# A change to a kernel

A Trainium2 kernel in raw Bass. Each change is traced through the code before it is run; then its result is given, and at the end why.

## The inputs

From the reference program:

~~~python
D_MODEL = 1024
BATCH = 1
SEQ = 512
DEPTH = 2
A_HEADS = 8
A_HEAD_DIM = 64
A_V_DIM = 2 * A_HEAD_DIM
A_WIDTH = A_HEADS * A_V_DIM
B_HEADS = 8
B_QK_DIM = 64
B_V_DIM = 128
B_WIDTH = B_HEADS * B_V_DIM
CONV_WIDTH = 4
CHUNK = 64
Q_BLOCK = 128
ROPE_THETA = 10000.0
EPS = 1e-6
NEG_INIT = -1e30
SPLITS = (
    A_HEADS * 2 * A_HEAD_DIM,
    A_HEADS * 2 * A_HEAD_DIM,
    A_WIDTH,
    A_WIDTH,
    2 * B_HEADS * B_QK_DIM,
    B_WIDTH,
    B_HEADS,
    B_HEADS,
    B_WIDTH,
    B_WIDTH,
    D_MODEL,
    D_MODEL,
)
D_IN = sum(SPLITS)
RET_HEADS = 4
RET_QK_DIM = 128
RET_V_DIM = 256
RET_CHUNK = 128
SB_HEADS = 8
SB_HEAD_DIM = 128
SB_BLOCK = 128
D_FF = 4 * D_MODEL
ROPE_BASE = 10000.0
NORM_EPS = 1e-6
GN_EPS = 1e-5
RET_QK = RET_HEADS * RET_QK_DIM
RET_V = RET_HEADS * RET_V_DIM
SB_W = SB_HEADS * SB_HEAD_DIM
IN_SIZES = (RET_QK, RET_QK, RET_V, RET_V, SB_W, SB_W, SB_W, D_MODEL, D_MODEL)
D_IN_2 = RET_QK * 2 + RET_V * 2 + SB_W * 3 + D_MODEL * 2
def setup_inputs(seed=0):
    out = dict(first_inputs(seed))
    for name, value in second_inputs(seed + 1).items():
        if name != "x":
            out[name + "_2"] = value
    return out
def setup_inputs(seed=0):
    import zlib
    import numpy as np
    out = dict(_drawn_inputs(seed))
    spreads = {}
    factors = {'q_norm_g': 6.205,
     'k_norm_g': 5.398,
     'attn_norm_g': 3.233,
     'conv_b': 5.672,
     'igate_b': 64.0,
     'mlstm_norm_g': 7.953,
     'g_mix_2': 2.984,
     'g_final_2': 7.397,
     'g_mlp_2': 3.921}
    for name, (base, spread) in spreads.items():
        noise = np.random.default_rng([zlib.crc32(name.encode()), seed]).standard_normal(out[name].shape)
        drawn = base * np.exp(spread * noise) if base else spread * noise
        out[name] = __import__('jax').numpy.asarray(drawn.astype(out[name].dtype))
    for name, factor in factors.items():
        out[name] = (out[name] * factor).astype(out[name].dtype)
    return out
~~~

## The kernel

This version passes the check below. Parts that the changes do not touch are left out, as marked.

~~~python
import math
from contextlib import ExitStack, contextmanager
import numpy as np
import concourse.bass as bass
from concourse import mybir
F32 = mybir.dt.float32
F32R = mybir.dt.float32r
BF16 = mybir.dt.bfloat16
I32 = mybir.dt.int32
ACT = mybir.ActivationFunctionType
ALU = mybir.AluOpType
AX_X = mybir.AxisListType.X
P = 128
D = 1024
S = 512
DEPTH = 2
KT = D // P
TB = S // P
EPS = 1e-6
GN_EPS = 1e-5
BIG_NEG = -1e30
A_HEADS, A_DH, A_DV = 8, 64, 128
B_HEADS, B_DK, B_DV = 8, 64, 128
AQ, AK, AV, AZ, BQK, BV, BO, BZ, GA1, GB1 = (KT * i for i in range(10))
GATES = 6 * D
R_HEADS, R_DK, R_DV = 4, 128, 256
S_HEADS, S_DH = 8, 128
QR, KR, VR, GR, QS, KS, VS, GA2, GB2 = 0, 4, 8, 16, 24, 32, 40, 48, 56
QOFF = [0, 128, 384, 768]
SOFF = [0, 512, 1024, 896]
# ... lines 31 to 50 left out
def constant_arrays():
# ... lines 52 to 54 left out
    c[:, C_MQ:C_MQ + P] = np.where(i[None, :] <= i[:, None], 0.0, BIG_NEG)
    key_major = np.where(i[:, None] <= i[None, :], 0.0, BIG_NEG)
    c[:, C_MS:C_MS + TB * P] = np.tile(key_major, (1, TB))
    c[:, C_MX:C_MX + P] = np.where(i[:, None] < i[None, :], 0.0, BIG_NEG)
# ... lines 59 to 61 left out
    c[:, C_INVF] = 10000.0 ** (-2.0 * (i % 32) / A_DH)
# ... lines 63 to 84 left out
class Place:
# ... lines 86 to 88 left out
    def loop(self, turns, **per):
# ... lines 90 to 94 left out
        for k in set(self.n) | set(per):
            grew = self.n.get(k, 0) - start.get(k, 0)
            assert grew == per.get(k, 0), f"one turn adds {grew} to {k}, not {per.get(k, 0)}"
            self.n[k] = start.get(k, 0) + turns * per.get(k, 0)
    def add(self, name, k=1):
        self.n[name] = self.n.get(name, 0) + k
        return k
    def at(self, name, more=0, div=1, times=1):
        v = (self.n.get(name, 0) + more) // div * times
        for reg, per in self.terms:
            k = per.get(name, 0)
            assert k % div == 0, (name, k, div)
            if k:
                v = reg * (k // div * times) + v
        return v
# ... lines 110 to 119 left out
PANELS_L2 = PANELS_R + PANELS_C + PANELS_D + 2 * (PANELS_UP + PANELS_DOWN)
PE_MISC_L1 = 50
PE_MISC_L2 = 20
ACT_L1 = 133
ACT_A = 8
# ... lines 125 to 132 stand in the diff
class Region:
    def __init__(self, nc, start, end):
        self.nc, self.cursor, self.end = nc, start, end
    def put(self, name, shape, dt=F32):
        size = int(np.prod(shape[1:])) * (2 if dt == BF16 else 4)
        buf = self.nc.alloc_sbuf_tensor_at(name, shape, dt, offset=self.cursor)
        self.cursor += (size + 31) // 32 * 32
        assert self.cursor <= self.end, (name, self.cursor - self.end)
        return buf
class Memory:
    def __init__(self, nc, ctx):
# ... lines 144 to 153 left out
        place = Region(nc, o_x, o_h)
        self.x = place.put("x", [P, TB, D])
        place = Region(nc, o_h, o_a)
        self.h_hi = place.put("h_hi", kts, F32R)
        self.h_lo = place.put("h_lo", kts, F32R)
        place = Region(nc, o_a, o_b)
        self.a_hi = place.put("a_hi", kts, F32R)
        self.a_lo = place.put("a_lo", kts, F32R)
        place = Region(nc, o_b, o_w)
        self.b_hi = place.put("b_hi", kts, F32R)
        self.b_lo = place.put("b_lo", kts, F32R)
        place = Region(nc, o_w, o_u)
        self.raw = place.put("raw", kw)
        self.w_hi = place.put("w_hi", kw, F32R)
        place = Region(nc, o_w, o_u)
        self.w_lo = place.put("w_lo", kw, F32R)
        place = Region(nc, o_u, o_rest)
        self.u_hi = place.put("u_hi", kts, F32R)
        self.u_lo = place.put("u_lo", kts, F32R)
        place = Region(nc, o_rest, nc.sbuf_top)
# ... lines 174 to 178 left out
        self.ident_b = place.put("ident_b", [P, P], BF16)
        self.mq_b = place.put("mq_b", [P, P], BF16)
# ... lines 181 to 184 left out
        self.sm = place.put("sm", [P, 96])
# ... lines 186 to 189 left out
        place = Region(nc, end, nc.sbuf_top)
# ... lines 191 to 193 left out
        place = Region(nc, at_cos, nc.sbuf_top)
# ... lines 195 to 198 left out
        place = Region(nc, at_cos, nc.sbuf_top)
        self.negg_lo = place.put("negg_lo", [8, S], F32R)
        place = Region(nc, at_cos, nc.sbuf_top)
        self.sig_a = place.put("sig_a", [P, S])
        self.sig_b = place.put("sig_b", [P, S])
        place = Region(nc, at_cos, nc.sbuf_top)
        self.sp = place.put("sp", [P, TRI])
        self.stk_lo = place.put("stk_lo", [P, S], F32R)
        place = Region(nc, at_cos, nc.sbuf_top)
        self.sp_lo = place.put("sp_lo", [P, TRI], F32R)
        place = Region(nc, o_u, o_rest)
        self.xn = place.put("xn", [P, TB, D])
        place = Region(nc, o_h, o_a)
        self.junk = place.put("junk", [P, TB, 512])
        self.g_fin = place.put("g_fin", [P, D])
        place = Region(nc, o_a, o_b)
        self.cst = place.put("cst", [P, CST])
        place = Region(nc, o_b, o_w)
# ... lines 217 to 222 left out
        place = Region(nc, o_b, o_w)
# ... lines 224 to 226 left out
        self.lqk = place.put("lqk", [P, 4, A_DH])
        self.lqp = place.put("lqp", [P, 2, A_DH])
# ... lines 229 to 235 left out
        self.p0 = place.put("p0", [P, TRI])
        self.p1 = place.put("p1", [P, TRI])
        self.sqh_q = place.put("sqh_q", [P, S], F32R)
        self.sqh_k = place.put("sqh_k", [P, S], F32R)
        place = Region(nc, o_u, o_rest)
# ... lines 241 to 249 left out
        self.sz = place.put("sz", [P, S])
        self.o_sb = place.put("o_sb", [P, TB, A_DV])
        self.o_sq = place.put("o_sq", [P, TB, A_DV])
        self.q_hi = place.put("q_hi", [P, S], F32R)
# ... lines 254 to 259 stand in the diff
        self.sgq = place.put("sgq", [P, S])
        self.sgk = place.put("sgk", [P, S])
        self.vTb = place.put("vTb", [P, S])
        self.va0 = place.put("va0", [P, TB, B_DV + 4])
        self.va1 = place.put("va1", [P, TB, B_DV + 4])
# ... lines 265 to 270 left out
        place = Region(nc, o_u, o_rest)
# ... lines 272 to 289 left out
        place = Region(nc, o_u + 4 * S * 4, o_rest)
        self.ro = place.put("ro", [P, TB, R_DV])
        place = Region(nc, o_u + 8 * S * 4, o_rest)
        self.sp_hi = place.put("sp_hi", [P, TRI], F32R)
        place = Region(nc, o_a, o_w)
        self.up_hi = place.put("up_hi", [P, 16, S], F32R)
        self.up_lo = place.put("up_lo", [P, 16, S], F32R)
        place = Region(nc, o_u, o_rest)
# ... lines 298 to 301 left out
        place = Region(nc, o_u + 2 * S * 4, o_rest)
        self.sql_q = place.put("sql_q", [P, S], F32R)
        self.sql_k = place.put("sql_k", [P, S], F32R)
        place = Region(nc, o_u, o_rest)
# ... lines 306 to 309 left out
        place = Region(nc, o_u + 4 * S * 4, o_rest)
        self.rq_lo = place.put("rq_lo", [P, S], F32R)
        self.rk_lo = place.put("rk_lo", [P, S], F32R)
        self.rq_hi = place.put("rq_hi", [P, S], F32R)
        self.rk_hi = place.put("rk_hi", [P, S], F32R)
        self.va = [self.va0, self.va1]
        self.rvT, self.rg = [self.rvT0, self.rvT1], [self.rg0, self.rg1]
        self.m, self.mm = [self.m0, self.m1], [self.mm0, self.mm1]
# ... lines 318 to 324 stand in the diff
rs_done rw_ready rv_ready rpv_done ro_ready roT_done branch_a branch_b u_ready const_in masks_ready up_ready
act_step x_done gain_in rms_ready h_hi_ready prm_in rstd_ready max_ready o_rstd_ready f_in row_ln_ready
rows_m_ready bsig_ready pcol_ready e_ready b_rstd_ready gate_ready og_ready ln_ready sA_ready sB_ready mask_in
pos_in angles_ready sin_ready lam_sum lam_exp rot_q_in rot_k_in sig_ready yq_ready yk_ready zg_ready table_in
dec_in rotq2_in rotk2_in rsig_ready var_ready r_rstd_ready up_sq_ready gfin_in dve_step stats_step x_in0 x_in1
# ... lines 330 to 332 left out
def program(nc, t, out):
    ctx = ExitStack()
    with ctx:
# ... lines 336 to 338 left out
        raw_in = [s[f"raw_in{i}"] for i in range(RING)]
        acc_free = [s["acc_free0"], s["acc_free1"]]
        acc = [m.bank[0], m.bank[1]]
        misc = m.bank[7]
        st = [m.bank[2][:, 0:512], m.bank[3][:, 0:384], m.bank[4][:, 0:256], m.bank[3][:, 384:512]]
# ... lines 344 to 352 stand in the diff
        @block.sync
        def _(sp):
            at = Place(sp)
            def panel(w, l, n):
                slot = at.slot(RING)
# ... lines 358 to 441 left out
        def _(pe):
            at = Place(pe)
            pe.sem_inc(s["used"], RING)
            pe.sem_inc(s["pv_done"], 1)
            def product(dst, hi, lo, rhs_hi, rhs_lo, first, last, **more):
                nc.tensor.matmul(dst, hi, rhs_lo, start=first, stop=False, **more)
                nc.tensor.matmul(dst, lo, rhs_hi, start=False, stop=False, **more)
                return nc.tensor.matmul(dst, hi, rhs_hi, start=False, stop=last, **more)
            def gemm(x_hi, x_lo, fresh=False):
# ... lines 451 to 454 left out
                for k in range(KT):
                    if fresh:
                        pe.wait_ge(s["h_ready"], at.at("norm", -1, times=KT) + (k + 1))
                    w = slice(k * P, k * P + P)
                    mm = product(acc[c][:], m.w_hi[:, slot, w], m.w_lo[:, slot, w], x_hi[:, k], x_lo[:, k],
                                 k == 0, k == KT - 1)
                mm.then_inc(s["used"], 1)
                at.add("panel")
                at.add("acc")
            def project(x_hi, x_lo, tiles, ready, before):
                for q in range(tiles // 2):
# ... lines 466 to 468 left out
                    for b in range(TB):
                        tok = slice(b * P, b * P + P)
                        if q == 0:
                            pe.wait_ge(s["x_done"], at.at("xb", times=TB) + (TB + b + 1))
                        for k in range(2):
                            w = slice(k * 512, k * 512 + 512)
                            kt = 2 * q + k
                            mm = product(xb[b][:], x_hi[:, kt, tok], x_lo[:, kt, tok], m.w_hi[:, slot, w],
                                         m.w_lo[:, slot, w], kt == 0, kt == tiles - 1)
                        if q == tiles // 2 - 1 and b < TB - 1:
                            mm.then_inc(s["xb_done"], 1)
                    mm.then_inc(s["used"], 1)
                    at.add("panel")
                at.add("xb")
            def misc_bank():
                pe.wait_ge(s["misc_free"], at.at("misc", 1))
                at.add("misc")
            def norm_turns():
# ... lines 487 to 489 left out
                for b in range(TB):
                    pe.wait_ge(s["xn_ready"], at.at("norm", times=TB) + (b + 1))
                    for k in range(TB):
                        mm = turn_block(k, b)
                        if b == TB - 1:
                            mm.then_inc(s["xT_done"], 1)
                for k in range(TB, KT):
                    pe.wait_ge(s["h_ready"], at.at("norm", times=KT) + (k - TB + 1))
                    for b in range(TB):
                        mm = turn_block(k, b)
                    mm.then_inc(s["xT_done"], 1)
            def turn4(dst, src):
                for b in range(TB):
                    mm = nc.tensor.transpose(dst[:, b * P:b * P + P], src(b), m.ident[:])
                return mm
            def group_sum(which, ahead):
# ... lines 506 to 509 left out
                nc.tensor.matmul(misc[:], m.grp[:], hi[:], start=False, stop=True).then_inc(s["ss_done"], 1)
            def value_turns(ahead):
                pe.wait_ge(s["vT_ready"], at.at("a", ahead + 1))
                misc_bank()
                turn4(misc, lambda b: m.vT[:, b * P:b * P + P]).then_inc(s["vT_done"], 1)
# ... lines 515 to 534 stand in the diff
                        o = QOFF[qb] + sb * P
                        mm = nc.tensor.transpose(turn[g][:, o - start:o - start + P], m.p0[:, o:o + P], m.ident[:])
                mm.then_inc(s["turned"], 1)
# ... lines 538 to 544 stand in the diff
                        o = QOFF[qb] + sb * P
                        mm = nc.tensor.matmul(pv[:, qb * P:qb * P + P], m.p1[:, o:o + P], m.v[:, sb],
                                              start=sb == 0, stop=sb == qb)
                if g == len(groups) - 1:
                    mm.then_inc(s["pv_done"], 1)
# ... lines 550 to 555 left out
            def gate_rows():
                pe.wait_ge(s["wif_ready"], at.at("layer", 1))
                misc_bank()
                for k in range(KT):
                    mm = product(misc[0:16, :], m.wif_hi[:, k], m.wif_lo[:, k], m.h_hi[:, k], m.h_lo[:, k],
                                 k == 0, k == KT - 1)
                mm.then_inc(s["gates_done"], 1)
            def row_turns():
# ... lines 564 to 567 left out
                for i, row in enumerate((m.grow, m.erow)):
                    for b in range(TB):
                        mm = nc.tensor.transpose(misc[:, (i * TB + b) * 8:(i * TB + b) * 8 + 8],
                                                 row[:, b * P:b * P + P], m.ident[0:8, 0:8])
                mm.then_inc(s["rowsT_done"], 1)
            def spread_gate(a):
                pe.wait_ge(s["sel_ready"], at.at("pair", 1))
                pe.wait_ge(s["hs_ready"], at.at("pair", times=2) + (a + 1))
                for bank in (2, 3):
                    nc.tensor.matmul(m.bank[bank][:], m.selp_r[:, a], m.negg_lo[:], start=True, stop=False)
                    nc.tensor.matmul(m.bank[bank][:], m.selp_r[:, a], m.negg_hi[:], start=False, stop=bank == 2)
                nc.tensor.matmul(m.bank[3][:], m.ident_b[:], m.ms_b[:], start=False,
                                 stop=True).then_inc(s["gb_done"], 1)
            def m_scores(a):
                if a == 0:
                    pe.wait_ge(s["bqk_ready"], at.at("pair", 1, times=2))
                r = slice(64 * a, 64 * a + 64)
                for sb in range(TB):
                    keys, tok = slice(sb * P, sb * P + P), slice(sb * P, S)
                    mm = product(mst[sb], m.yk_hi[r, keys], m.yk_lo[r, keys], m.yq_hi[r, tok], m.yq_lo[r, tok],
                                 True, True)
                mm.then_inc(s["bs_done"], 1)
# ... lines 590 to 593 left out
            def m_values(a):
                pe.wait_ge(s["bw_ready"], at.at("pair", times=2) + (a + 1))
                pe.wait_ge(s["bv_ready"], at.at("pair", times=2) + (a + 1))
                for qb in range(TB):
                    o = (qb % 2) * (B_DV + 4)
                    for sb in range(qb + 1):
                        w = SOFF[sb] + (qb - sb) * P
                        mm = nc.tensor.matmul(m.bank[2 + qb // 2][:, o:o + B_DV + 1], m.e[:, w:w + P],
                                              m.va[a][:, sb, 0:B_DV + 1], start=sb == 0, stop=sb == qb)
                mm.then_inc(s["bpv_done"], 1)
# ... lines 604 to 607 left out
            def z_scores(a):
# ... lines 609 to 611 left out
                for sb in range(TB):
                    keys, tok = slice(sb * P, sb * P + P), slice(sb * P, S)
                    product(st[sb], m.stk_hi[:, keys], m.stk_lo[:, keys], m.stq_hi[:, tok], m.stq_lo[:, tok],
                            sb < TB - 1, False, skip_group_check=True)
                    mm = nc.tensor.matmul(st[sb][:, 0:P], m.ident_b[:], m.mx_b[:], start=False, stop=True,
                                          skip_group_check=True)
                mm.then_inc(s["z_done"], 1)
# ... lines 619 to 622 left out
            def stick_sums(a):
                pe.wait_ge(s["sp_ready"], at.at("r", times=2) + (a + 1))
                for sb in range(TB):
                    n = S - sb * P
                    for sp in (m.sp_lo, m.sp_hi):
                        mm = nc.tensor.matmul(st[sb], m.ntri[:], sp[:, SOFF[sb]:SOFF[sb] + n],
                                              start=False, stop=True, skip_group_check=True)
                    for later in range(sb + 1, TB):
                        n = S - later * P
                        for sp in (m.sp_lo, m.sp_hi):
                            mm = nc.tensor.matmul(st[sb][:, (later - sb) * P:], m.neg1[:],
                                                  sp[:, SOFF[later]:SOFF[later] + n],
                                                  start=False, stop=True, skip_group_check=True)
                mm.then_inc(s["c_done"], 1)
            def s_values(a):
# ... lines 638 to 640 left out
                for sb in range(TB):
                    n = S - sb * P
                    w = slice(SOFF[sb], SOFF[sb] + n)
                    mm = product(m.bank[5][:, sb * P:S], m.sv_hi[:, sb], m.sv_lo[:, sb], m.sw_hi[:, w],
                                 m.sp_lo[:, w], sb == 0, sb == TB - 1)
                mm.then_inc(s["so_done"], 1)
# ... lines 647 to 650 left out
            def r_scores():
                pe.wait_ge(s["rqk_ready"], at.at("r", 1, times=2))
                for sb in range(TB):
                    keys, tok = slice(sb * P, sb * P + P), slice(sb * P, S)
                    mm = product(st[sb], m.rk_hi[:, keys], m.rk_lo[:, keys], m.rq_hi[:, tok], m.rq_lo[:, tok],
                                 True, True)
                mm.then_inc(s["rs_done"], 1)
            def r_values():
                pe.wait_ge(s["rw_ready"], at.at("r", 2))
                pe.wait_ge(s["rv_ready"], at.at("r", 1, times=2))
                for qb in range(TB):
                    o = (qb % 2) * R_DV
                    for sb in range(qb + 1):
                        w = SOFF[sb] + (qb - sb) * P
                        mm = product(m.bank[5 + qb // 2][:, o:o + R_DV], m.sw_hi[:, w:w + P], m.sp_lo[:, w:w + P],
                                     m.rv_hi[:, sb], m.rv_lo[:, sb], sb == 0, sb == qb)
                mm.then_inc(s["rpv_done"], 1)
            def r_output_turns(half):
# ... lines 669 to 671 left out
                turn4((misc, m.bank[2])[half], lambda b: m.ro[:, b, half * P:half * P + P]).then_inc(s["roT_done"], 1)
# ... lines 673 to 688 left out
            with at.loop(DEPTH, panel=PANELS_L1, acc=PANELS_L1 - PANELS_D, xb=2, norm=1, layer=1, merge=1,
# ... lines 690 to 718 left out
                for g in range(len(groups)):
                    weight_turns(g)
                for g in range(len(groups)):
# ... lines 722 to 793 left out
        def _(act):
            at = Place(act)
            activation = nc.scalar.activation
            def own(ins):
                ins.then_inc(s["act_step"], at.add("own"))
                act.wait_ge(s["act_step"], at.at("own"))
# ... lines 800 to 810 left out
            def high_part(hi, ready, scale):
                c = panel_done()
                activation(hi[:], acc[c][:], ACT.Copy, scale=scale).then_inc(ready, 1)
# ... lines 814 to 818 left out
            def inv_sqrt(dst, src, scale, eps, ready):
                own(activation(dst, src, ACT.Ln, bias=eps, scale=scale))
                activation(dst, dst, ACT.Exp, scale=-0.5).then_inc(ready, 1)
            def sums_of_squares():
                halves = m.x[:].rearrange("p b (c d) -> p b c d", c=2)
                for b in range(TB):
                    act.wait_ge(s["x_done"], at.at("proj", times=KT) + (b + 1))
                    ins = activation(m.junk[:, b], halves[:, b, 0], ACT.Square, accum_out=m.sm[:, b:b + 1])
                own(ins)
                own(activation(m.sm[:, 80:84], m.sm[:, 0:4], ACT.Identity, bias=m.col[:, 2:3], scale=1.0 / D))
                for b in range(TB):
                    act.wait_ge(s["x_done"], at.at("proj", times=KT) + (TB + b + 1))
                    own(activation(m.junk[:, b], halves[:, b, 1], ACT.Square, accum_out=m.sm[:, b:b + 1]))
                    inv_sqrt(m.sm[:, 4 + b:5 + b], m.sm[:, b:b + 1], 1.0 / D, m.sm[:, 80 + b:81 + b], s["rms_ready"])
            def norm(gain):
# ... lines 834 to 836 left out
                for k in range(KT):
                    act.wait_ge(s["xT_done"], at.at("norm", times=KT) + (k + 1))
                    activation(m.h_hi[:, k], xb[k % TB][:], ACT.Copy,
                               scale=m.g_norm[:, k:k + 1]).then_inc(s["h_hi_ready"], 1)
# ... lines 841 to 843 left out
            def layer_parameters(l):
                for dst, src in ((m.prm[:, 0:PRM_IN], of_layer("prm", l)),
                                 (m.prm[:, LAM_INIT:LAM_INIT + 1], t["lam_init"][bass.ds(l, 1)].to_broadcast([P, 1])),
                                 (m.lqk[:].rearrange("p a b -> p (a b)"),
                                  t["lambda_qk"][bass.ds(l, 1)].to_broadcast([P, 4 * A_DH])),
# ... lines 849 to 854 left out
            def qk_out(which, dst, sq_buf):
                c = panel_done()
                activation(sq_buf[:], acc[c][:], ACT.Square).then_inc(s["sq_ready"], 1)
                own(activation(dst[:], acc[c][:], ACT.Copy, scale=m.prm[:, G_QK + which:G_QK + which + 1]))
                act.sem_inc(acc_free[c], 1)
            def group_rstd(which, sq_buf, ahead):
                act.wait_ge(s["ss_done"], at.at("a", ahead, times=2) + (which + 1))
                own(activation(sq_buf[:], misc[:], ACT.Ln, bias=m.col[:, 2:3], scale=1.0 / A_DH))
                act.sem_inc(s["misc_free"], 1)
                activation(sq_buf[:], sq_buf[:], ACT.Exp, scale=-0.5).then_inc(s["rstd_ready"], 1)
            def values_out(ahead):
                act.wait_ge(s["vT_done"], at.at("a", ahead + 1))
                own(activation(m.v[:].rearrange("p b e -> p (b e)"), misc[:], ACT.Copy))
# ... lines 868 to 880 stand in the diff
                act.wait_ge(s["turned"], at.at("a", times=len(groups)) + (g + 1))
                o = QOFF[groups[g][0]]
                activation(m.p1[:, o:o + turn[g].shape[-1]], turn[g], ACT.Copy).then_inc(s["aT_ready"], 1)
            def head_rstd():
                act.wait_ge(s["pv_done"], at.at("a", 2))
                for b in range(TB):
                    ins = activation(m.o_sq[:, b], pv[:, b * P:b * P + P], ACT.Square,
                                     scale=m.sm[:, 36 + 2 * b:37 + 2 * b], accum_out=m.sm[:, 48 + b:49 + b])
                own(ins)
                inv_sqrt(m.sm[:, 52:56], m.sm[:, 48:52], 1.0 / A_DV, m.col[:, 2:3], s["o_rstd_ready"])
            def sigmoid_out(dst, ready, free):
                c = panel_done()
                ins = activation(dst[:], acc[c][:], ACT.Sigmoid)
                if free:
                    own(ins)
                    act.sem_inc(acc_free[c], 1)
                    act.sem_inc(ready, 1)
                else:
                    ins.then_inc(ready, 1)
            def gate_rows():
                act.wait_ge(s["gates_done"], at.at("layer", 1))
                own(activation(m.g16[:], misc[0:16, :], ACT.Identity, bias=m.prm[0:16, BIASES:BIASES + 1]))
                act.sem_inc(s["misc_free"], 1)
# ... lines 904 to 906 left out
                own(activation(m.lrow[:], m.lrow[:], ACT.Exp, scale=-1.0))
                activation(m.lrow[:], m.lrow[:], ACT.Ln, bias=m.col[0:8, 4:5]).then_inc(s["row_ln_ready"], 1)
            def gate_floor():
                act.wait_ge(s["rows_m_ready"], at.at("layer", 1))
                activation(m.erow[:], m.erow[:], ACT.Exp, scale=-1.0).then_inc(s["erow_ready"], 1)
# ... lines 912 to 914 left out
            def m_decays(a):
                act.wait_ge(s["gb_done"], at.at("pair", times=2) + (a + 1))
                act.wait_ge(s["pcol_ready"], at.at("pair", 1))
                for sb in range(TB):
                    bias, o = m.pcol[:, a, sb:sb + 1], SOFF[sb]
                    ins = activation(m.e[:, o:o + P], m.bank[3][:, sb * P:sb * P + P], ACT.Exp, bias=bias)
                    if sb < TB - 1:
                        ins = activation(m.e[:, o + P:o + S - sb * P], m.bank[2][:, (sb + 1) * P:S], ACT.Exp,
                                         bias=bias)
                ins.then_inc(s["e_ready"], 1)
            def m_values_out(a):
                act.wait_ge(s["bvT_done"], at.at("pair", times=2) + (a + 1))
                own(activation(m.va[a][:, :, 0:B_DV], misc[:].rearrange("p (b e) -> p b e", e=P), ACT.Copy))
                act.sem_inc(s["misc_free"], 1)
                act.sem_inc(s["bv_ready"], 1)
            def m_rstd(a):
                act.wait_ge(s["hs_ready"], at.at("pair", times=2) + (a + 2))
                for b in range(TB):
                    ins = activation(m.h_sq[:, b], m.hs[:, b], ACT.Square, accum_out=m.sm[:, 68 + b:69 + b])
                own(ins)
                inv_sqrt(m.sm[:, 72:76], m.sm[:, 68:72], 1.0 / B_DV, m.col[:, 2:3], s["b_rstd_ready"])
# ... lines 936 to 938 left out
            def softplus_parts(a):
                act.wait_ge(s["z_done"], at.at("r", times=2) + (a + 1))
                activation(m.sp[:, 0:512], m.bank[2][:], ACT.Abs)
                activation(m.sp[:, 512:1024], m.bank[3][:], ACT.Abs)
                own(activation(m.sp[:, 1024:1280], m.bank[4][:, 0:256], ACT.Abs))
                own(activation(m.sp[:], m.sp[:], ACT.Exp, scale=-1.0))
                activation(m.sp[:], m.sp[:], ACT.Ln, bias=m.col[:, 4:5]).then_inc(s["ln_ready"], 1)
            def stick_weights(a):
                act.wait_ge(s["c_done"], at.at("r", times=2) + (a + 1))
                activation(m.sp[:, 0:512], m.bank[2][:], ACT.Exp)
                activation(m.sp[:, 512:1024], m.bank[3][:], ACT.Exp)
                activation(m.sp[:, 1024:1280], m.bank[4][:, 0:256], ACT.Exp).then_inc(s["exp_ready"], 1)
# ... lines 951 to 979 left out
            with at.loop(DEPTH, panel=PANELS_L1, acc=PANELS_L1 - PANELS_D, norm=1, proj=1, layer=1, a=A_HEADS,
# ... lines 981 to 987 left out
                activation(m.sm[:, 10:12], m.sm[:, 8:10], ACT.Exp).then_inc(s["lam_exp"], 1)
# ... lines 989 to 993 left out
                copy_out(m.vT, s["vT_ready"])
# ... lines 995 to 997 left out
                with at.loop(A_HEADS - 1, panel=4, acc=4, a=1, own=ACT_A):
# ... lines 999 to 1008 left out
                    copy_out(m.vT, s["vT_ready"])
# ... lines 1010 to 1016 left out
                for g in range(len(groups)):
# ... lines 1018 to 1049 left out
            with at.loop(DEPTH, panel=PANELS_L2, acc=PANELS_L2 - PANELS_D - 2 * PANELS_DOWN, norm=2, proj=3,
# ... lines 1051 to 1053 left out
                with at.loop(R_HEADS, panel=12, acc=12, r=1, own=ACT_R) as i:
# ... lines 1055 to 1080 left out
                    inv_sqrt(m.sm[:, 64:68], m.sm[:, 56:64].rearrange("p (b k) -> p b k", k=2)[:, :, 1], 1.0,
# ... lines 1082 to 1087 left out
                with at.loop(2, panel=PANELS_UP + PANELS_DOWN, acc=16, up=16, proj=1, own=16):
                    with at.loop(4, panel=4, acc=4, up=4, own=4):
                        for j in range(4):
# ... lines 1091 to 1094 left out
                            activation(m.mm[j % 2][:], m.m[j % 2][:], ACT.Square).then_inc(s["up_sq_ready"], 1)
# ... lines 1096 to 1104 left out
        def _(dve):
            at = Place(dve)
            tt, ts, stt = nc.vector.tensor_tensor, nc.vector.tensor_scalar, nc.vector.scalar_tensor_tensor
            for name, credit in (("acc_free0", 1), ("acc_free1", 1), ("misc_free", 1), ("on_ready", 1), ("hs_ready", 1),
# ... lines 1109 to 1111 left out
            def own(ins):
                ins.then_inc(s["dve_step"], at.add("own"))
                dve.wait_ge(s["dve_step"], at.at("own"))
# ... lines 1115 to 1122 left out
            def split(hi, lo, src, ready):
                own(ts(hi, src, 1.0, None, ALU.mult))
# ... lines 1125 to 1127 left out
            def norm():
                for b in range(TB):
                    dve.wait_ge(s["rms_ready"], at.at("norm", times=TB) + (b + 1))
                    ts(m.xn[:, b], m.x[:, b], m.sm[:, 4 + b:5 + b], None, ALU.mult).then_inc(s["xn_ready"], 1)
# ... lines 1132 to 1147 left out
            def lambdas():
                dve.wait_ge(s["prm_in"], at.at("layer", 1, times=PRM_DMAS * 16))
                own(ts(m.wif_hi[:], m.wif[:], 1.0, None, ALU.mult))
                tt(m.wif_lo[:], m.wif[:], m.wif_hi[:].bitcast(F32), ALU.subtract).then_inc(s["wif_ready"], 1)
                own(tt(m.lqp[:], m.lqk[:].rearrange("p (a two) d -> p a two d", two=2)[:, :, 0],
                       m.lqk[:].rearrange("p (a two) d -> p a two d", two=2)[:, :, 1], ALU.mult))
                nc.vector.tensor_reduce(m.sm[:, 8:10], m.lqp[:], AX_X, ALU.add).then_inc(s["lam_sum"], 1)
                lam_init, gain = m.prm[:, LAM_INIT:LAM_INIT + 1], m.prm[:, G_A_SCALED:G_A_SCALED + 1]
# ... lines 1156 to 1161 stand in the diff
                own(tt(neg_lambda, neg_lambda, lam_init, ALU.subtract))
            def gate_rows():
                dve.wait_ge(s["row_ln_ready"], at.at("layer", 1))
                own(ts(m.fcum[:], m.frow[:], 0.0, None, ALU.min))
                own(tt(m.fcum[:], m.fcum[:], m.lrow[:], ALU.subtract))
                own(nc.vector.tensor_tensor_scan(m.frow[:], m.fcum[:], m.zrow[:], 0.0, ALU.add, ALU.add))
                own(tt(m.grow[:], m.g16[0:8], m.frow[:], ALU.subtract))
                own(nc.vector.tensor_tensor_scan(m.erow[:], m.grow[:], m.grow[:], BIG_NEG, ALU.max, ALU.max))
                own(ts(m.negg[:], m.erow[:], -1.0, None, ALU.mult))
                split(m.negg_hi[:], m.negg_lo[:], m.negg[:], s["rows_ready"])
                tt(m.erow[:], m.erow[:], m.frow[:], ALU.add).then_inc(s["rows_m_ready"], 1)
            def rotate(x, rot, cos, sin, rstd):
                tt(x[:], x[:], cos[:], ALU.mult)
                own(tt(rot[:], rot[:], sin[:], ALU.mult))
                ins = tt(x[:], x[:], rot[:], ALU.add)
                if rstd is not None:
                    own(ins)
                    dve.wait_ge(*rstd[1])
                    ins = tt(x[:], x[:], rstd[0][:], ALU.mult)
                own(ins)
            def split_squares(which, ahead):
                dve.wait_ge(s["sq_ready"], at.at("a", ahead, times=2) + (which + 1))
                hi, lo, sq_buf = ((m.sqh_q, m.sql_q, m.sq_q), (m.sqh_k, m.sql_k, m.sq_k))[which]
                split(hi[:], lo[:], sq_buf[:], s["sq_split"])
            def rotate_qk(which, ahead):
                x, rot, sqb = ((m.xq, m.rot_q, m.sq_q), (m.xk, m.rot_k, m.sq_k))[which]
                dve.wait_ge(s["rot_k_in" if which else "rot_q_in"], at.at("a", ahead + 1, times=64))
                rotate(x, rot, m.cos, m.sin,
# ... lines 1190 to 1204 stand in the diff
                l0, ratio = m.sm[:, 28 + 2 * i:29 + 2 * i], m.sm[:, 44 + i:45 + i]
                own(nc.vector.reciprocal(m.sm[:, 36 + 2 * qb:38 + 2 * qb], m.sm[:, 28 + 2 * i:30 + 2 * i]))
                own(stt(ratio, l0, m.prm[:, NEG_LAMBDA:NEG_LAMBDA + 1], m.sm[:, 37 + 2 * qb:38 + 2 * qb],
                        ALU.mult, ALU.mult))
# ... lines 1209 to 1222 stand in the diff
                       m.sm[:, 36:44].rearrange("p (b k) -> p b k", k=2)[:, :, 0:1], ALU.mult))
                tt(m.o_sb[:], pv[:].rearrange("p (b e) -> p b e", e=P),
                   m.sm[:, 56:60].unsqueeze(2).to_broadcast([P, TB, P]), ALU.mult).then_inc(s["on_ready"], 1)
            def head_gate():
                dve.wait_ge(s["sig_ready"], at.at("a", 1))
# ... lines 1228 to 1230 left out
            def head_branch(k):
                dve.wait_ge(s["oT_done"], at.at("a", 1))
                own(stt(m.sz[:], misc[:], m.prm[:, G_A_SCALED:G_A_SCALED + 1], m.sz[:], ALU.mult, ALU.mult))
                dve.sem_inc(s["misc_free"], 1)
                split(tile(m.a_hi, k), tile(m.a_lo, k), m.sz[:], s["branch_a"])
            def convolve(y, kt, ready):
# ... lines 1237 to 1239 left out
                own(ts(y[:], a[:], w[A_TAPS - 1], m.prm[:, bass.ds(kt + CONV_B, 1)], ALU.mult, ALU.add))
# ... lines 1241 to 1245 left out
            def m_weights(a):
                dve.wait_ge(s["e_ready"], at.at("pair", times=2) + (a + 1))
                dve.wait_ge(s["bs_done"], at.at("pair", times=2) + (a + 1))
                for sb in range(TB):
                    w = slice(SOFF[sb], SOFF[sb] + S - sb * P)
                    ins = tt(m.e[:, w], mst[sb], m.e[:, w], ALU.mult)
                ins.then_inc(s["bw_ready"], 1)
            def m_output(j, a):
                dve.wait_ge(s["bpv_done"], at.at("pair", times=2) + (a + 1))
                outs = [m.bank[2 + k][:, 0:2 * (B_DV + 4)].rearrange("p (b e) -> p b e", e=B_DV + 4) for k in range(2)]
                den, mag = m.sm[:, 56:60], m.sm[:, 60:64]
                for k in range(2):
                    ins = nc.vector.tensor_copy(den[:, 2 * k:2 * k + 2], outs[k][:, :, B_DV])
                own(ins)
# ... lines 1260 to 1262 left out
                for k in range(2):
                    ins = tt(m.hs[:, 2 * k:2 * k + 2], outs[k][:, :, 0:B_DV],
                             den[:, 2 * k:2 * k + 2].unsqueeze(2).to_broadcast([P, 2, B_DV]), ALU.mult)
                ins.then_inc(s["hs_ready"], 1)
            def m_normalised(a):
                dve.wait_ge(s["b_rstd_ready"], at.at("pair", times=2) + (a + 1))
                tt(m.hs[:], m.hs[:], m.sm[:, 72:76].unsqueeze(2).to_broadcast([P, TB, B_DV]),
# ... lines 1270 to 1279 left out
            def m_branch(j, a):
                dve.wait_ge(s["boT_done"], at.at("pair", times=2) + (a + 1))
                own(stt(m.gate[:], misc[:], m.prm[:, G_B:G_B + 1], m.gate[:], ALU.mult, ALU.mult))
                dve.sem_inc(s["misc_free"], 1)
# ... lines 1284 to 1299 left out
            def stick_low_parts(a):
                for hi, lo, scale, ready in ((m.stq_hi, m.stq_lo, S_DH ** -0.5, s["stq_ready"]),
# ... lines 1302 to 1304 left out
                    own(stt(lo[:], acc[c][:], scale, hi[:].bitcast(F32), ALU.mult, ALU.subtract))
# ... lines 1306 to 1308 left out
            def softplus(a):
                dve.wait_ge(s["ln_ready"], at.at("r", times=2) + (a + 1))
                for i, n in enumerate((512, 512, 256)):
                    w = slice(512 * i, 512 * i + n)
                    ins = stt(m.sp[:, w], m.bank[2 + i][:, 0:n], 0.0, m.sp[:, w], ALU.max, ALU.add)
                own(ins)
                split(m.sp_hi[:], m.sp_lo[:], m.sp[:], s["sp_ready"])
            def stick_values_low(a):
# ... lines 1317 to 1319 left out
                dve.sem_inc(s["misc_free"], 1)
# ... lines 1321 to 1324 left out
            def r_values_low(half):
                dve.wait_ge(s["rv_hi_ready"], at.at("r", times=2) + (half + 1))
                w = slice(half * P, half * P + P)
                own(tt(m.rv_lo[:, :, w], misc[:].rearrange("p (b e) -> p b e", e=P),
                       m.rv_hi[:, :, w].bitcast(F32), ALU.subtract))
                dve.sem_inc(s["misc_free"], 1)
                dve.sem_inc(s["rv_ready"], 1)
            def stick_branch(i, a):
                dve.wait_ge(s["so_done"], at.at("r", times=2) + (a + 1))
                hi, lo = tile(m.b_hi, i * 2 + a), tile(m.b_lo, i * 2 + a)
                own(ts(hi, m.bank[5][:], 1.0, None, ALU.mult))
                own(tt(lo, m.bank[5][:], hi.bitcast(F32), ALU.subtract))
                dve.sem_inc(s["so_free"], 1)
                dve.sem_inc(s["branch_b"], 1)
            def r_weights():
                dve.wait_ge(s["rs_done"], at.at("r", 1))
                dve.wait_ge(s["dec_in"], at.at("r", 1, times=16))
                for sb in range(TB):
                    n = S - sb * P
                    ins = tt(m.sp[:, SOFF[sb]:SOFF[sb] + n], st[sb], m.dec[:, 0:n], ALU.mult)
                own(ins)
                split(m.sw_hi[:], m.sp_lo[:], m.sp[:], s["rw_ready"])
            def r_statistics():
                dve.wait_ge(s["rpv_done"], at.at("r", 1))
                for b in range(TB):
                    ins = nc.vector.bn_stats(m.sm[:, 12 + 6 * b:18 + 6 * b],
                                             m.bank[5 + b // 2][:, (b % 2) * R_DV:(b % 2) * R_DV + R_DV])
                own(ins)
                dve.sem_inc(s["stats_step"], 1)
                for b in range(TB):
                    ins = nc.vector.bn_aggr(m.sm[:, 56 + 2 * b:58 + 2 * b], m.sm[:, 12 + 6 * b:18 + 6 * b])
                ins.then_inc(s["var_ready"], 1)
            def r_normalised():
                dve.wait_ge(s["r_rstd_ready"], at.at("r", 1))
                for b in range(TB):
                    ins = ts(m.ro[:, b], m.bank[5 + b // 2][:, (b % 2) * R_DV:(b % 2) * R_DV + R_DV],
                             m.sm[:, 56 + 2 * b:57 + 2 * b], m.sm[:, 64 + b:65 + b], ALU.subtract, ALU.mult)
                ins.then_inc(s["ro_ready"], 1)
# ... lines 1363 to 1367 left out
            def r_branch(i, half):
                dve.wait_ge(s["roT_done"], at.at("r", times=2) + (half + 1))
                own(tt(m.rg[half][:], (misc, m.bank[2])[half][:], m.rg[half][:], ALU.mult))
                dve.sem_inc(s[("misc_free", "bank2_free")[half]], 1)
# ... lines 1372 to 1375 left out
            own(ts(m.ang[:], m.ang[:], m.col[:, 0:1], None, ALU.mult))
            own(ts(m.turns[:], m.ang[:], 1.0 / (2 * math.pi), None, ALU.mult))
# ... lines 1378 to 1382 left out
            def wrap(x):
                own(ts(m.turns[:], x[:], math.pi, -2 * math.pi, ALU.is_gt, ALU.mult))
# ... lines 1385 to 1390 left out
            for x in (m.red, m.red2):
                ts(x[:], x[:], SIN_MAX, -SIN_MAX, ALU.min, ALU.max).then_inc(s["angles_ready"], 1)
# ... lines 1393 to 1402 left out
            for dst, c in ((m.ntri, C_TRI), (m.neg1, C_NEG1), (m.grp, C_GRP)):
                ts(dst[:], m.cst[:, c:c + P], 1.0, None, ALU.mult).then_inc(s["masks_ready"], 1)
            with at.loop(DEPTH, panel=PANELS_L1, acc=PANELS_L1 - PANELS_D, norm=1, proj4=2, layer=1, a=A_HEADS,
# ... lines 1406 to 1435 left out
                dve.sem_inc(s["misc_free"], 1)
# ... lines 1437 to 1442 left out
                with at.loop(B_HEADS // 2, panel=8, acc=8, pair=1, own=DVE_B) as j:
                    dve.wait_ge(s["sel_in"], at.at("pair", 1, times=16))
                    ts(m.selp_r[:], m.selp[:], 1.0, None, ALU.mult).then_inc(s["sel_ready"], 1)
                    ts(m.pcol[:], m.gcol[:, bass.ds(j * 2, 2)], 1.0, None, ALU.mult).then_inc(s["pcol_ready"], 1)
# ... lines 1447 to 1557 left out
~~~

## The check

Each version is built for the chip and then run in the instruction-level simulator with its race detector on. The run must end, and the outputs must be finite and agree with the reference within bounds. A version can fail by a data race, a semaphore race, a deadlock, NaN or inf, wrong values, a read of memory that it has not written, or a refusal by the build. The simulator fills memory that was never written with NaN and refuses most reads of bytes that still belong to an earlier tile.

## Change 1, to the kernel above

~~~diff
--- before.py
+++ after.py
@@ -125,8 +125,8 @@
 ACT_B = 10
 ACT_L2 = 112
 ACT_R = 11
-DVE_L1 = 359
-DVE_A = 25
+DVE_L1 = 335
+DVE_A = 22
 DVE_B = 28
 DVE_L2 = 196
 DVE_R = 33
@@ -254,6 +254,7 @@
         self.q_lo = place.put("q_lo", [P, S], F32R)
         self.k_hi = place.put("k_hi", [P, S], F32R)
         self.k_lo = place.put("k_lo", [P, S], F32R)
+        self.mq_row = place.put("mq_row", [P, S])
         place = Region(nc, o_u, o_rest)
         self.yq = place.put("yq", [P, S])
         self.yk = place.put("yk", [P, S])
@@ -318,7 +319,7 @@
         self.bank = [ctx.enter_context(nc.psum_tensor(f"bank{i}", [P, 512], F32)) for i in range(8)]
 SEMAPHORES = """
 raw_in0 raw_in1 raw_in2 raw_in3 acc_free0 acc_free1 split out_ready out_done used w_step pv_done h_ready
-misc_free xn_ready xT_done sq_ready ss_done vT_ready vT_done qk_ready scores_done a_ready p_ready turned
+misc_free xn_ready xT_done sq_ready ss_done vT_ready vT_done qk_ready scores_done rows_begun score1_done a_ready p_ready turned
 v_ready aT_ready on_ready oT_done wif_ready gates_done rows_ready erow_ready pe_step rowsT_done sel_in
 hs_ready gb_done bqk_ready bs_done bvT_ready bvT_done bw_ready bv_ready bpv_done bon_ready boT_done sk_ready
 z_done svT_ready svT_done sp_ready c_done sw_ready sv_ready so_free so_done rvT_ready rvT_done rqk_ready
@@ -344,9 +345,10 @@
         mst = [m.bank[4][:, 0:512], m.bank[5][:, 0:384], m.bank[6][:, 0:256], m.bank[5][:, 384:512]]
         sq = [[m.bank[4 + k][:, 384:512], m.bank[6][:, 256 * k:256 * k + 256], m.bank[4 + k][:, 0:384],
                m.bank[2 + k][:, 0:512]] for k in range(2)]
-        groups = ((0, 1), (2,), (3,))
-        order = (1, 0, 2, 3)
-        turn = [m.bank[6][:, 0:384], m.bank[4][:, 0:384], m.bank[2][:, 0:512]]
+        groups = ((3,), (2,), (0, 1))
+        order = (3, 1, 2, 0)
+        turn = [m.bank[2][:, 0:512], m.bank[4][:, 0:384], m.bank[6][:, 0:384]]
+        pairs = ((1, 3), (3, 2), (2, 1), (0, 0))
         pv = m.bank[3]
         xb = [m.bank[2 + i] for i in range(TB)]
         block = ctx.enter_context(nc.Block())
@@ -515,20 +517,22 @@
             def scores():
                 pe.wait_ge(s["qk_ready"], at.at("a", 1, times=2))
                 pe.wait_ge(s["on_ready"], at.at("a", 1))
-                for k in range(2):
-                    r = slice(64 * k, 64 * k + 64)
-                    for qb in ((1, 3, 2, 0), (3, 2, 1, 0))[k]:
-                        if (k, qb) == (1, 1):
-                            pe.wait_ge(s["scores_done"], at.at("a", times=2) + 1)
-                        tok, keys = slice(qb * P, qb * P + P), slice(0, (qb + 1) * P)
-                        product(sq[k][qb], m.q_hi[r, tok], m.q_lo[r, tok], m.k_hi[r, keys], m.k_lo[r, keys],
-                                True, False)
-                        mm = nc.tensor.matmul(sq[k][qb][:, qb * P:qb * P + P], m.ident_b[:], m.mq_b[:],
-                                              start=False, stop=True)
-                        if (k, qb) in ((0, 1), (1, 0)):
-                            mm.then_inc(s["scores_done"], 1)
+                for both in pairs:
+                    if both[1] == 1:
+                        pe.wait_ge(s["score1_done"], at.at("a", 1))
+                    for part in range(3):
+                        for k, qb in enumerate(both):
+                            r = slice(64 * k, 64 * k + 64)
+                            tok, keys = slice(qb * P, qb * P + P), slice(0, (qb + 1) * P)
+                            q = m.q_lo if part == 1 else m.q_hi
+                            key = m.k_lo if part == 0 else m.k_hi
+                            mm = nc.tensor.matmul(sq[k][qb], q[r, tok], key[r, keys], start=part == 0, stop=part == 2)
+                            if part == 2 and both == pairs[0] and k == 0:
+                                mm.then_inc(s["score1_done"], 1)
+                            elif part == 2 and both in pairs[1:] and (k, qb) in ((0, 3), (1, 1), (1, 0)):
+                                mm.then_inc(s["scores_done"], 1)
             def weight_turns(g):
-                pe.wait_ge(s["a_ready"], at.at("a", times=TB) + (g + 2))
+                pe.wait_ge(s["a_ready"], at.at("a", times=TB) + (1, 3, 4)[g])
                 start = QOFF[groups[g][0]]
                 for qb in groups[g]:
                     for sb in range(qb + 1):
@@ -538,7 +542,7 @@
             def values(g):
                 if g == 0:
                     pe.wait_ge(s["v_ready"], at.at("a", 1))
-                    pe.wait_ge(s["p_ready"], at.at("a", times=TB) + TB)
+                    pe.wait_ge(s["max_ready"], at.at("a", times=TB) + TB)
                 pe.wait_ge(s["aT_ready"], at.at("a", times=len(groups)) + (g + 1))
                 for qb in groups[g]:
                     for sb in range(qb + 1):
@@ -868,13 +872,12 @@
                 act.sem_inc(s["misc_free"], 1)
                 act.sem_inc(s["v_ready"], 1)
             def exponentials():
-                act.wait_ge(s["pv_done"], at.at("a", 1))
                 for j, qb in enumerate(order):
-                    act.wait_ge(s["max_ready"], at.at("a", times=3) + (1, 2, 2, 3)[j])
+                    act.wait_ge(s["max_ready"], at.at("a", times=TB) + (j + 1))
+                    w = slice(QOFF[qb], QOFF[qb] + (qb + 1) * P)
                     for k, p in enumerate((m.p0, m.p1)):
                         i = 2 * j + k
-                        ins = activation(p[:, QOFF[qb]:QOFF[qb] + (qb + 1) * P], sq[k][qb], ACT.Exp,
-                                         bias=m.sm[:, 20 + i:21 + i], scale=A_DH ** -0.5,
+                        ins = activation(p[:, w], p[:, w], ACT.Exp, bias=m.sm[:, 20 + i:21 + i], scale=-1.0,
                                          accum_out=m.sm[:, 28 + i:29 + i])
                     ins.then_inc(s["p_ready"], 1)
             def turned_out(g):
@@ -1156,6 +1159,8 @@
                 neg_lambda = m.prm[:, NEG_LAMBDA:NEG_LAMBDA + 1]
                 own(ts(gain, lam_init, -1.0, 1.0, ALU.mult, ALU.add))
                 own(tt(gain, gain, m.prm[:, G_A:G_A + 1], ALU.mult))
+                nc.vector.memset(m.mq_row[:, 0:(TB - 1) * P], 0.0)
+                nc.vector.tensor_copy(m.mq_row[:, (TB - 1) * P:], m.mq_b[:])
                 nc.vector.memset(m.zrow[:], 0.0).then_inc(s["dve_step"], at.add("own"))
                 dve.wait_ge(s["lam_exp"], at.at("layer", 1))
                 own(tt(neg_lambda, m.sm[:, 11:12], m.sm[:, 10:11], ALU.subtract))
@@ -1190,15 +1195,17 @@
                        (sqb, (s["rstd_ready"], at.at("a", ahead, times=2) + (which + 1))))
                 hi, lo = ((m.q_hi, m.q_lo), (m.k_hi, m.k_lo))[which]
                 split(hi[:], lo[:], x[:], s["qk_ready"])
-            def maxima(banks):
-                for i in banks:
-                    for k in range(2):
-                        ins = nc.vector.tensor_reduce(m.sm[:, 12 + 2 * i + k:13 + 2 * i + k], sq[k][order[i]],
-                                                      AX_X, ALU.max)
-                own(ins)
-                w = slice(2 * banks[0], 2 * banks[-1] + 2)
-                ts(m.sm[:, 20:28][:, w], m.sm[:, 12:20][:, w], -(A_DH ** -0.5), None,
-                   ALU.mult).then_inc(s["max_ready"], 1)
+            def maxima(i):
+                qb = order[i]
+                if i < 3:
+                    dve.wait_ge(s["scores_done"], at.at("a", times=3) + (i + 1))
+                    dve.sem_inc(s["rows_begun"], 1)
+                for k, p in enumerate((m.p0, m.p1)):
+                    ins = nc.vector.tensor_tensor_reduce(
+                        p[:, QOFF[qb]:QOFF[qb] + (qb + 1) * P], sq[k][qb], m.mq_row[:, (TB - 1 - qb) * P:],
+                        op0=ALU.add, op1=ALU.min, scale=-(A_DH ** -0.5), scalar=-BIG_NEG,
+                        accum_out=m.sm[:, 20 + 2 * i + k:21 + 2 * i + k])
+                ins.then_inc(s["max_ready"], 1)
             def combine(i):
                 qb = order[i]
                 dve.wait_ge(s["p_ready"], at.at("a", times=TB) + (i + 1))
@@ -1209,14 +1216,11 @@
                 w = slice(QOFF[qb], QOFF[qb] + (qb + 1) * P)
                 stt(m.p0[:, w], m.p1[:, w], ratio, m.p0[:, w], ALU.mult, ALU.add).then_inc(s["a_ready"], 1)
             def weights():
-                dve.wait_ge(s["scores_done"], at.at("a", 1, times=2))
-                maxima((0,))
-                maxima((1, 2))
-                combine(0)
-                combine(1)
-                maxima((3,))
-                combine(2)
-                combine(3)
+                dve.wait_ge(s["pv_done"], at.at("a", 1))
+                for i in range(TB):
+                    maxima(i)
+                for i in range(TB):
+                    combine(i)
             def head_normalised():
                 dve.wait_ge(s["o_rstd_ready"], at.at("a", 1))
                 own(tt(m.sm[:, 56:60].unsqueeze(2), m.sm[:, 52:56].unsqueeze(2),
~~~

### Trace

1. The hunks, in order.
   - Constants: DVE_L1 359→335, DVE_A 25→22.
   - Memory: `mq_row` [P, S] (2048 bytes a partition) after `k_lo`, in the region from `o_u` to `o_rest`.
   - Semaphores: `rows_begun` and `score1_done` added.
   - Tables: `groups`, `order` and `turn` reordered; `pairs` new.
   - PE `scores`: product parts interleaved over the two halves of a head (banks 2 to 6), mask matmul gone, three increments of `scores_done` a head.
   - PE `weight_turns`: wait offsets (1, 3, 4). PE `values`: `max_ready` instead of `p_ready`.
   - ACT `exponentials`: `pv_done` wait gone, four `max_ready` waits, reads p0/p1 in place.
   - DVE `lambdas`: fills `mq_row`. DVE `maxima` and `weights`: one fused instruction per half, writing p0/p1 and sm columns 20 to 27.

2. Counters. The old `maxima` called `own` once per call, three calls a head; the new one has no `own`. So 25-3=22, and over eight heads 359-24=335. In `lambdas` the two new instructions add no count, and the `zrow` memset still adds one. Both constants agree with the code.

3. Score banks. With `sq`, the pairs as (k=0, k=1) are: (1,3) bank 6[0:256] and bank 3; (3,2) bank 2 and bank 5[0:384]; (2,1) bank 4[0:384] and bank 6[256:512]; (0,0) bank 4[384:512] and bank 5[384:512]. Does interleaving break accumulation? The Trainium skill on PSUM says that a first matmul clears the has_written bits of its whole bank. Within each pair the banks differ, and each pair ends (part 2) before the next begins. Bank 4's second group starts after its first is complete, and that data stays. Part 0 is hi·lo, part 1 lo·hi, part 2 hi·hi, the same three terms as `product`.

4. Row tiles. k=0 uses rows 0-63 and k=1 rows 64-127, and the same skill page warns that different row tiles writing one bank at once collide. Only bank 6 is written from both: (0,1) in pair 1 and (1,1) in pair 3. Pair 3 has `both[1] == 1`, so `pe.wait_ge(s["score1_done"], at.at("a", 1))` precedes it; the increment is on pair 1's k=0 part 2, once a head. At head 0 the wait is for 1, at head 7 for 8. Bank 4 is k=0 in both uses and bank 5 is k=1 in both. No collision remains.

5. `scores_done`. Matches after pair 1: (0,3) in pair 2, (1,1) in pair 3, (1,0) in pair 4. That is three a head, as `times=3` requires. Head 0 waits for 1, 2, 3; head 3 for 10, 11, 12; head 7 for 22, 23, 24.
   - i=0, qb 3 reads banks 2 and 3. (1,3) was issued in pair 1, before (0,3); the TensorE page of the Trainium skill says MATMULs start and complete in program order, so both are complete. PE then writes only banks 4 to 6.
   - i=1, qb 1 reads bank 6 in both halves after pair 3, while PE writes banks 4 and 5.
   - i=2, qb 2 reads banks 4 and 5 after the last matmul. i=3 needs no new wait.
   No DVE read meets a PE write in one bank.

6. `rows_begun` is incremented and no printed line waits on it. Is a guard missing? Step 5 shows no score matmul that needs to follow a DVE read inside one head. `scores_done` is raised by PE alone, in order. The semaphore is simply unused.

7. The new instruction. in0 is PSUM, in1 is `mq_row` in SBUF, output p0/p1 in SBUF: one PSUM input on VectorE, which is allowed, all fp32. Width of `mq_row[:, (3-qb)*128:]` is (qb+1)*128: 128, 256, 384, 512, equal to each `sq[k][qb]`. The mask's diagonal block lies in columns 384 to 511, so it meets the last 128 keys. The value is -(s+mask)/8, minimum from 1e30, which gives -max/8 in sm. ACT then computes exp(-p + sm) = exp((s-max)/8); masked elements hold 1.25e29 and become 0. The accumulator columns 20+2i+k are the bias columns 20+i of `exponentials` (i=2j+k). Values agree.

8. `mq_row` before its first read. Memset covers columns 0:384, the copy 384:512, disjoint. Before VectorE reads what it wrote itself, it needs a wait or an explicit drain; the `zrow` memset after them increments `dve_step`, and the next `own` waits for the count including it, so both writes are complete. `mq_b` was already filled for the old PE mask; its writer is left out. `xn`, in the same region, covers its first 16 KiB. The seven named buffers before `mq_row` (`sz` through `k_lo`, 2 KiB each, 14 KiB) follow nine left-out lines; `xq`, `xk`, `rot_q`, `rot_k`, `sq_q`, `sq_k`, `vT` and `v` may be among them.
   Does it fit? `u_hi` and `u_lo` need 32 KiB if `kts` is [P, KT, S]. Eight further 2 KiB buffers would give 30 KiB, and `mq_row` would end at exactly 32 KiB. The lines and `o_rest` are left out, so the total cannot be formed. Phase-B buffers may overwrite the bytes, but each layer refills them in `lambdas`.

9. p0/p1 reuse. DVE now writes them first, after `dve.wait_ge(s["pv_done"], at.at("a", 1))`: 1 at head 0 (credit), 2 at head 1. The prior head's PV matmuls read p1 and follow the transposes that read p0, as well as ACT's turned copies via `aT_ready`. ACT's removed `pv_done` wait is replaced through `max_ready`, raised by the k=1 instruction; k=0 precedes it on VectorE's in-order queue. sm 20 to 27 are rewritten only after the prior head's `p_ready` waits in `combine`.

10. Turns and PV. `order` (3,1,2,0): the group (3,) needs combine 1, (2,) the third, (0,1) the fourth, which matches (1,3,4). Every `a_ready` follows all maxima on DVE, so banks 2, 4 and 6 are free for turns. `turn` widths: 512 from QOFF 768, 384 from 384, 384 from 0. ACT's write of p1 for a group follows `turned`, hence the combine that read it. `values(0)` starts in bank 3 after `max_ready` 4a+4, when `sq[1][3]` has been read.

11. Cycles and next head. DVE runs four maxima, needing only scores and the old `pv_done`; ACT then exponentiates, DVE combines, PE turns. No arrow goes back. The next `scores` waits `on_ready`, after `pv` was read, and PE itself has passed all `aT_ready` waits. The later `rotate_qk` overwrite of q/k follows `scores_done`'s third count, the last matmul, if DVE's left-out body keeps it after `weights`. No printed waiter keeps an old count of `max_ready` or `scores_done`.

12. No fault is established. The riskiest access is PE's write of bank 6 from the second row tile, closed by the `score1_done` wait. The remaining doubt is whether 2 KiB were free after `k_lo`. The forecast is a pass.

Verdict before the run: it passes the check (chance of passing: 77 in 100).

### Result

The version passed the check. It also gave the right result on a Trainium2 chip.

## Why change 1 passed

A near version failed with a data race:

~~~text
PsumBankConflict: PSUM bank conflict (core 0): DVE READ(bank4) and the earlier PE WRITE(bank4) both use PSUM bank 4, partitions 0-31, and nothing orders them: the earlier instruction is PE instruction #159 and engine DVE is only synchronized with PE instructions through #153.
Prior Instruction I-1421 :  PE Matmult out=[dt.float32@bank4_set+384:[[512, 128], [1, 128]]] in=[dt.float32r@k_hi_128_set:[[512, 64], [1, 128]], dt.float32r@q_hi_126_set:[[512, 64], [1, 128]]] start_tensor_calc=False stop_tensor_calc=True tile_size=(64, 128) tile_position=(0, 0) 
[cut]
~~~

From that version to this one:

~~~diff
--- before.py
+++ after.py
@@ -320,5 +320,5 @@
 SEMAPHORES = """
 raw_in0 raw_in1 raw_in2 raw_in3 acc_free0 acc_free1 split out_ready out_done used w_step pv_done h_ready
-misc_free xn_ready xT_done sq_ready ss_done vT_ready vT_done qk_ready scores_done score1_done a_ready p_ready turned
+misc_free xn_ready xT_done sq_ready ss_done vT_ready vT_done qk_ready scores_done rows_begun score1_done a_ready p_ready turned
 v_ready aT_ready on_ready oT_done wif_ready gates_done rows_ready erow_ready pe_step rowsT_done sel_in
 hs_ready gb_done bqk_ready bs_done bvT_ready bvT_done bw_ready bv_ready bpv_done bon_ready boT_done sk_ready
@@ -347,5 +347,5 @@
                m.bank[2 + k][:, 0:512]] for k in range(2)]
         groups = ((3,), (2,), (0, 1))
-        order = (3, 2, 1, 0)
+        order = (3, 1, 2, 0)
         turn = [m.bank[2][:, 0:512], m.bank[4][:, 0:384], m.bank[6][:, 0:384]]
         pairs = ((1, 3), (3, 2), (2, 1), (0, 0))
@@ -530,8 +530,8 @@
                             if part == 2 and both == pairs[0] and k == 0:
                                 mm.then_inc(s["score1_done"], 1)
-                            elif part == 2 and both in pairs[1:] and (k, qb) in ((0, 3), (0, 2), (1, 1), (1, 0)):
+                            elif part == 2 and both in pairs[1:] and (k, qb) in ((0, 3), (1, 1), (1, 0)):
                                 mm.then_inc(s["scores_done"], 1)
             def weight_turns(g):
-                pe.wait_ge(s["a_ready"], at.at("a", times=TB) + (1, 2, 4)[g])
+                pe.wait_ge(s["a_ready"], at.at("a", times=TB) + (1, 3, 4)[g])
                 start = QOFF[groups[g][0]]
                 for qb in groups[g]:
@@ -1198,5 +1198,7 @@
             def maxima(i):
                 qb = order[i]
-                dve.wait_ge(s["scores_done"], at.at("a", times=TB) + (i + 1))
+                if i < 3:
+                    dve.wait_ge(s["scores_done"], at.at("a", times=3) + (i + 1))
+                    dve.sem_inc(s["rows_begun"], 1)
                 for k, p in enumerate((m.p0, m.p1)):
                     ins = nc.vector.tensor_tensor_reduce(
~~~

Banks 4 and 5 are the weakest place. PE writes (0,2) to `m.bank[4][:, 0:384]` in pair 3 and (0,0) to `[:, 384:512]` of that bank in pair 4. With `order = (3, 1, 2, 0)`, the second DVE row block waits for the (1,1) increment and reads only bank 6, while PE works in banks 4 and 5. Query block 2 waits for the third increment, on (1,0), the last score matmul.

In the near version, `order = (3, 2, 1, 0)` let block 2 read bank 4 after the second increment, on (0,2). The message fits exactly. I-1421 writes `bank4_set+384` with `stop_tensor_calc=True`: it is (0,0)'s last part, PE #159. Counting back through the interleaved issue, (0,2)'s last part is #153, the point to which DVE was synchronized. The columns were disjoint; the bank was the same. The Trainium skill's PSUM page gives the rule: guard by bank × quadrant, not by address.

The row-tile danger, in bank 6, is held by the `score1_done` wait, which the near version has too. `rows_begun` has no waiter in the diff, so it orders nothing; the near version lacks it, but no run of this version without it is shown.

The trace in hindsight. The forecast was right. Step 5 decided it: it puts "PE writes banks 4 and 5" beside the DVE read of bank 6, and holds block 2 until "after the last matmul". That is the hazard the near version met. 

Step 8's space total and the filling of `mq_b` rested on left-out lines, as did step 11's overwrite of q and k. The pass settles that `mq_row` fits and is filled in time, and that no race was reported on q and k. Step 12 named bank 6 as riskiest; its loss was not run, whereas bank 4 is what broke in the near version.

To carry over. When scores are handed to the reader block by block, list for each count the banks the producer still has to write, and check that the reader's block shares no bank with them, even at disjoint columns.
